# A change to a kernel

A Trainium2 kernel in Tile for eight cores. Each change is traced through the code before it is run; then its result is given, and at the end why.

## The inputs

From the reference program:

~~~python
D_MODEL = 1024
BATCH = 1
SEQ = 256
DEPTH = 2
N_HEADS = 8
HEAD_DIM = 128
N_KV_HEADS = 2
ROPE_FRACTION_DIV = 4
ROPE_THETA = 500000.0
IDX_HEADS = 8
IDX_DIM = 64
TOPK_MAX = 256
Q_BLOCK = 128
CONF_WIDTH = D_MODEL
CONF_KERNEL = 31
SC_WIDTH = D_MODEL
SC_KERNEL = 3
FFN_DIM = 2816
FFN_KERNEL = 3
N_BRANCH = 3
NORM_EPS = 1e-6
Q_COLS = N_HEADS * HEAD_DIM
KV_COLS = N_KV_HEADS * HEAD_DIM
IQ_COLS = IDX_HEADS * IDX_DIM
IK_COLS = IDX_DIM
IW_COLS = IDX_HEADS
A_COLS = 2 * CONF_WIDTH
C_COLS = 3 * SC_WIDTH
G_COLS = N_BRANCH * D_MODEL
_IN_SIZES = (Q_COLS, KV_COLS, KV_COLS, IQ_COLS, IK_COLS, IW_COLS, A_COLS, C_COLS, G_COLS)
N_IN = sum(_IN_SIZES)
IN_SPLITS = tuple(sum(_IN_SIZES[:i + 1]) for i in range(len(_IN_SIZES) - 1))
kernel_name = "hybrid_gated_conformer_dsa_shortconv"
_drawn_inputs = setup_float32
def setup_float32(seed: int = 0) -> dict:
    key = jax.random.key(0)
    ks = jax.random.split(key, 20)
    f32 = jnp.float32
    def nrm(k, shape, scale):
        return jax.random.normal(k, shape, f32) * scale
    L = DEPTH
    return {
        "x": nrm(ks[0], (BATCH, SEQ, D_MODEL), 1.0),
        "norm1_g": 1.0 + nrm(ks[1], (L, D_MODEL), 0.05),
        "w_in": nrm(ks[2], (L, D_MODEL, N_IN), D_MODEL ** -0.5),
        "q_norm_g": 1.0 + nrm(ks[3], (L, HEAD_DIM), 0.05),
        "k_norm_g": 1.0 + nrm(ks[4], (L, HEAD_DIM), 0.05),
        "w_attn_out": nrm(ks[5], (L, Q_COLS, D_MODEL), Q_COLS ** -0.5),
        "conf_conv_w": nrm(ks[6], (L, CONF_KERNEL, CONF_WIDTH), CONF_KERNEL ** -0.5),
        "conf_conv_b": nrm(ks[7], (L, CONF_WIDTH), 0.01),
        "conf_ln_g": 1.0 + nrm(ks[8], (L, CONF_WIDTH), 0.05),
        "conf_ln_b": nrm(ks[9], (L, CONF_WIDTH), 0.01),
        "w_conf_out": nrm(ks[10], (L, CONF_WIDTH, D_MODEL), CONF_WIDTH ** -0.5),
        "sc_conv_w": nrm(ks[11], (L, SC_KERNEL, SC_WIDTH), SC_KERNEL ** -0.5),
        "w_sc_out": nrm(ks[12], (L, SC_WIDTH, D_MODEL), SC_WIDTH ** -0.5),
        "w_o": nrm(ks[13], (L, D_MODEL, D_MODEL), D_MODEL ** -0.5),
        "norm2_g": 1.0 + nrm(ks[14], (L, D_MODEL), 0.05),
        "w_up": nrm(ks[15], (L, D_MODEL, 2 * FFN_DIM), D_MODEL ** -0.5),
        "ffn_conv_w": nrm(ks[16], (L, FFN_KERNEL, 2 * FFN_DIM), FFN_KERNEL ** -0.5),
        "ffn_conv_b": nrm(ks[17], (L, 2 * FFN_DIM), 0.01),
        "w_down": nrm(ks[18], (L, FFN_DIM, D_MODEL), FFN_DIM ** -0.5),
    }
def setup_float32(seed=0):
    import zlib
    import numpy as np
    out = dict(_drawn_inputs(seed))
    spreads = {}
    factors = {'q_norm_g': 6.515,
     'k_norm_g': 6.47,
     'conf_conv_b': 5.057,
     'conf_ln_b': 8.0,
     'ffn_conv_b': 5.096}
    for name, (base, spread) in spreads.items():
        noise = np.random.default_rng([zlib.crc32(name.encode()), seed]).standard_normal(out[name].shape)
        drawn = base * np.exp(spread * noise) if base else spread * noise
        out[name] = __import__('jax').numpy.asarray(drawn.astype(out[name].dtype))
    for name, factor in factors.items():
        out[name] = (out[name] * factor).astype(out[name].dtype)
    return out
def setup_inputs():
    return {k: jnp.asarray(v).astype(jnp.bfloat16) for k, v in setup_float32(0).items()}
~~~

## The kernel

This version passes the check below. Parts that the changes do not touch are left out, as marked.

~~~python
import numpy as np
from concourse import mybir, bass
from concourse.masks import make_identity
bf = mybir.dt.bfloat16
f16 = mybir.dt.float16
f32 = mybir.dt.float32
f32r = mybir.dt.float32r
AF = mybir.ActivationFunctionType
OP = mybir.AluOpType
# ... lines 10 to 16 stand in the diff
    vec = (None, MESH)
    return {
        "w_attn_out": col, "w_conf_out": col, "w_sc_out": col, "w_o": col,
        "w_down": (None, MESH, None),
# ... lines 21 to 23 left out
def _tab(rd):
    pos = np.arange(256, dtype=np.float32)
    f = 500000.0 ** (-np.arange(0, rd, 2, dtype=np.float32) / rd)
    a = (pos[:, None] * f).astype(np.float32)
    return np.cos(a), np.sin(a)
def _consts():
    def tok(a, rep=1):
# ... lines 31 to 42 stand in the diff
    Sn = np.concatenate([-sa, sa], 1).reshape(2, 128, 32)
    rows = []
    for c in range(8):
        h, isk = c % 2, float(c < 4)
        c2 = C[h] if isk else np.ones((128, 32))
        s2 = Sn[h] if isk else np.zeros((128, 32))
        B = isk * EPS + (1 - isk)
        v = np.array([128 ** -0.5, 128 ** -0.5, isk * 128 ** -0.5, EPS, 0, (1 - h) * B, 0, EPS, h * B, isk, 1 - isk])
        rows.append(np.concatenate([C[0], C[1], c2, Sn[0], Sn[1], s2, np.tile(v, (128, 1))], 1))
    return np.ascontiguousarray(np.concatenate(rows, 0).astype(np.float32))
def kernel(tc, ins, outs):
    nc = tc.nc
    G = [list(range(8))]
    out = outs[0]
    V, S, P, T = nc.vector, nc.scalar, nc.gpsimd, nc.tensor
    pid = nc.sync.partition_id()
    ptn = nc.tensor.partition_id()
# ... lines 60 to 66 stand in the diff
        def mmps(dt=f32):
            return pmm.tile([128, 512 if dt == f32 else 1024], dt, name="mm")
        def lgps():
            return plg.tile([128, 512], f32, name="lg")
        def tpps(dt=f32):
            return ptp.tile([128, 512 if dt == f32 else 1024], dt, name="tp")
# ... lines 73 to 78 left out
        def load(dst, src, depth=None):
            i = nc.sync.dma_start(out=dst, in_=src)
# ... lines 81 to 85 left out
            chain.append(i)
            return i
        def small(dst, src):
            nc.sync.dma_start(out=dst, in_=src)
        ones = sb.tile([128, 2], f32, name="ones")
        V.memset(ones[:], 1.0)
        onesr = sb.tile([128, 2], f32r, name="onesr")
        V.tensor_copy(out=onesr[:], in_=ones[:])
        mhalf = sb.tile([128, 4], f32, name="mhalf")
        V.memset(mhalf[:], -0.5)
# ... lines 96 to 98 left out
        identb = sb.tile([128, 128], bf, name="identb")
        V.tensor_copy(out=identb[:], in_=ident)
        ident16 = sb.tile([128, 128], f16, name="ident16")
        V.tensor_copy(out=ident16[:], in_=ident)
        junk = sb.tile([128, 512], f16, name="junk")
        V.memset(junk[:], 0.0)
        xfin = sb.tile([128, 2, 8, 128], bf, name="xfin")
        xt0 = sb.tile([128, 3, 1024], bf, name="wdn")
        xt = xt0[:, 0:2, :]
        hi0 = sb.tile([128, 2, 8, 128], f16, name="dn")[:].rearrange("p b k c -> p (b k c)").rearrange("p (k t) -> p k t", k=8)
        lo0 = sb.tile([128, 6, 3, 128], f16, name="fd")[:].rearrange("p a b c -> p (a b c)")[:, 0:2048].rearrange("p (k t) -> p k t", k=8)
        h0 = sb.tile([128, 8, 258], f16, name="up")[:, :, 0:256]
        for b in range(2):
            load(xt[:, b, :], ins["x"][0][b * 128:(b + 1) * 128, :])
        g1r = sb.tile([16, 128], bf, name="g1r")
        S.dma_start(out=g1r[:], in_=ins["norm1_g"][:, :].rearrange("l (k p) -> (l k) p", p=128))
        warm = sb.tile([128, 2], f32, name="warm")
        S.activation(warm[:], ones[:], AF.Tanh)
# ... lines 117 to 127 stand in the diff
        for l in range(2):
            d = {}
            for n, shp in (("iq", [128, 8, 129]), ("q", [128, 8, 128]), ("kv", [128, 8, 128]), ("C", [128, 8, 8, 128]),
                           ("ao", [128, 8, 128]), ("co", [128, 8, 128]), ("so", [128, 8, 128]),
                           ("wo", [128, 8, 128]), ("up", [128, 8, 2, 352]), ("dn", [128, 3, 1024])):
                d[n] = sb.tile(shp, bf, name=f"w{n}{l}" if n not in ("up", "dn") else f"w{n}")
            W.append(d)
        def wview(ap):
            return ap.rearrange("(k p) c -> p k c", p=128)
        def load_iq(l, dep):
            w_in, d = ins["w_in"][l], W[l]
            load(d["iq"][:, :, 0:64], wview(w_in[:, bass.ds(pid * 64 + 1536, 64)]), dep)
            load(d["iq"][:, :, 64:65], wview(w_in[:, bass.ds(pid + 2112, 1)]), dep)
            load(d["iq"][:, :, 65:129], wview(w_in[:, 2048:2112]), dep)
        def load2(dst, src, dep, qs=(0, 1)):
            for q in qs:
                load(dst[:, 4 * q:4 * q + 4, :], wview(src[512 * q:512 * q + 512, :]), dep)
        def load_qkv(l, dep):
            w_in, d = ins["w_in"][l], W[l]
            load2(d["q"][:], w_in[:, bass.ds(pid * 128, 128)], dep)
            load2(d["kv"][:], w_in[:, bass.ds((pid // 2) * 128 + 1024, 128)], dep)
        def load_c(l, js, dep, qs=(0, 1)):
            for j in js:
                load2(W[l]["C"][:, :, j, :], ins["w_in"][l][:, bass.ds(pid * 128 + 2120 + 1024 * j, 128)], dep, qs)
        OUTW = dict(so="w_sc_out", co="w_conf_out", ao="w_attn_out", wo="w_o")
        def load_o(l, dep, names=("so", "co", "ao", "wo")):
            d = W[l]
            for n in names:
                src = OUTW[n]
                if n == "ao":
                    load(d[n][:], wview(ins[src][l]), dep)
                else:
                    load(d[n][:], ins[src][l].rearrange("(p k) c -> p k c", k=8), dep)
        def load_up(l, dep, qs=(0, 1), hs=(0, 1)):
            d = W[l]
            for q in qs:
                for h in hs:
                    load(d["up"][:, 4 * q:4 * q + 4, h, :],
                         wview(ins["w_up"][l][512 * q:512 * q + 512, bass.ds(pid * 352 + 2816 * h, 352)]), dep)
        def load_dn(l, dep):
            d, wd = W[l], ins["w_down"][l]
            load(d["dn"][:, 0, :], wd[0:128, :], dep)
            load(d["dn"][:, 1, :], wd[128:256, :], dep)
# ... lines 171 to 177 stand in the diff
        mk, nmk = pcc[:, 201:202], pcc[:, 202:203]
        gqb = sb.tile([128, 2, 2, 128], bf, name="gqb")
        small(cst[:], cdram[:, :])
        load_qkv(0, 4)
        small(pcc[:], pdram[bass.ds(pid * 128, 128), :])
# ... lines 183 to 194 stand in the diff
        prmh = sb.tile([128, 10], f32, name="prmh")
        prf = sb.tile([128, 3, 16], f32, name="prf")
        prfh = sb.tile([128, 3, 16], f32, name="prfh")
        g1c = sb.tile([128, 16], f32, name="g1c")
        DG = []
        for l in range(2):
            cd = sb.tile([128, 31, 128], bf, name="cd")
            sd = sb.tile([128, 3, 128], bf, name=f"sd{l}")
            fd = sb.tile([128, 6, 3, 128], bf, name="fd")
            DG.append((cd, sd, fd))
        def diag(l, kind, k, eng="v"):
            cd, sd, fd = DG[l]
# ... lines 207 to 209 left out
            elif kind == "s":
                o, c = sd[:, k, :], prw[:, 62 + l * 3 + k:63 + l * 3 + k]
# ... lines 212 to 216 left out
            if eng != "s":
                (V if eng == "v" else P).tensor_scalar(out=o, in0=idn, scalar1=c, scalar2=None, op0=OP.mult)
            else:
                S.activation(o, idn, AF.Copy, scale=c)
        todo1 = [("c", k) for k in range(31)] + [("s", k) for k in range(3)] + [("f", k) for k in range(18)]
        def diags1(n, eng="v"):
            for _ in range(min(n, len(todo1))):
                diag(1, *todo1.pop(0), eng)
        rx = {}
        for n, shp, dt in (("hi", [128, 8, 256], f16), ("lo", [128, 8, 256], f16), ("h", [128, 8, 256], f16),
# ... lines 227 to 233 left out
        with tc.collective(replica_groups=G, shared_outs=allr, sems=80) as cc:
            semi = [0]
            def xch(dst, src, **pat):
                s = cc.sems[semi[0]]
                semi[0] += 1
                inc = cc.remote_dma_broadcast_einops(dst, src, remote_sem=s, **pat)
# ... lines 240 to 247 left out
            def bs(b):
                return slice(b * 128, (b + 1) * 128)
# ... lines 250 to 296 left out
            tp = tpps(bf)
# ... lines 298 to 311 left out
            for l in range(2):
                w = W[l]
                cd, sd, fd = DG[l]
                X = wk.tile([128, 2, 130], f32, name="X")
# ... lines 316 to 326 left out
                def qmm(n):
                    for _ in range(n):
                        s_, part, k = qlist.pop(0)
# ... lines 330 to 336 left out
                def proj(ps, j, ks=range(8), a="h"):
                    for k in ks:
                        T.matmul(ps[:, 0:256], w["C"][:, k, j, :], act_in[a][:, k, :], start=(k == 0), stop=(k == 7))
                    return ps
                if l == 0:
                    for k in range(9):
                        if k < 8:
                            S.activation(hi0[:, k, :], xTv(k), AF.Copy, scale=g1c[:, k:k + 1])
                            V.scalar_tensor_tensor(out=lo0[:, k, :], in0=xTv(k), scalar=g1c[:, k:k + 1], in1=hi0[:, k, :],
                                                   op0=OP.mult, op1=OP.subtract)
# ... lines 347 to 349 left out
                        if k == 1:
                            S.activation(prw[:], stp[:, 0:68], AF.Copy)
                            S.activation(prwh[:], stp[:, 0:68], AF.Copy, scale=0.5)
# ... lines 353 to 356 left out
                    V.tensor_copy(out=X[:, 0, 0:129], in_=pq[0][:, 0:129])
                    S.activation(X[:, 1, 0:129], pq[1][:, 0:129], AF.Copy)
# ... lines 359 to 362 left out
                else:
# ... lines 364 to 366 left out
                    for b in range(2):
                        for i, p in enumerate(("hi", "lo")):
                            iqmm([(b, p, k) for k in range(8)])
# ... lines 370 to 376 stand in the diff
                t1 = wk.tile([128, 4, 16], f32, name="it1")
                t2 = wk.tile([128, 4, 16], f32, name="it2")
                for q in ((slice(0, 4),) if l == 0 else (slice(0, 2), slice(2, 4))):
                    V.tensor_tensor(out=t1[:, q], in0=X4[:, q, 0:16], in1=CI[:, q], op=OP.mult)
                    V.tensor_tensor(out=t2[:, q, 0:8], in0=X4[:, q, 8:16], in1=SI[:, q, 0:8], op=OP.mult)
                    V.tensor_tensor(out=t2[:, q, 8:16], in0=X4[:, q, 0:8], in1=SI[:, q, 8:16], op=OP.mult)
                    V.tensor_tensor(out=X4[:, q, 0:16], in0=t1[:, q], in1=t2[:, q], op=OP.add)
                iqT = wk.tile([65, 256], f32, name="iqT")
                ikT = wk.tile([64, 256], f32, name="ikT")
                def t_iq():
                    tp0 = tpps()
                    for b in range(2):
                        T.transpose(tp0[0:65, bs(b)], X[:, b, 0:65], ident)
                    tp = tpps()
                    for b in range(2):
                        T.transpose(tp[0:64, bs(b)], X[:, b, 65:129], ident)
                    gi = V.tensor_copy(out=iqT[:], in_=tp0[0:65, 0:256])
                    xch(rx["iq"][:], iqT[:].rearrange("p (s t) -> p s t", s=8), **A2A)
                    return gi, tp
# ... lines 396 to 398 left out
                def e1op():
                    P.tensor_scalar(out=e1[:, 0], in0=cB0, scalar1=ms[:, 0:1], scalar2=None, op0=OP.mult)
                    P.tensor_scalar(out=e1[:, 1], in0=cB1, scalar1=ms[:, 1:2], scalar2=None, op0=OP.mult)
                    P.tensor_tensor(out=e1[:, 0], in0=e1[:, 0], in1=e1[:, 1], op=OP.add)
                thg = wk.tile([128, 256], f32, name="thg")
                if l == 0:
# ... lines 405 to 407 left out
                    for k in (5, 6, 7):
                        P.tensor_tensor(out=h0[:, k, :], in0=hi0[:, k, :], in1=rr[:], op=OP.mult)
                    for s_ in range(2):
                        P.tensor_copy(out=gq3[:, 0, s_, :], in_=gqb[:, 0, 0, :])
                    P.tensor_scalar(out=gq3[:, 0, 2, :], in0=gqb[:, 1, 0, :], scalar1=mk, scalar2=nmk, op0=OP.mult, op1=OP.add)
                    S.activation(identk[:, 0], ident, AF.Copy, scale=mk)
                    S.activation(identk[:, 1], ident, AF.Copy, scale=nmk)
                    S.activation(selneg[:], selneg_f, AF.Copy)
                    P.tensor_copy(out=identk16[:], in_=identk[:])
                    h0op((0, 1, 2, 3, 4))
                    qmm(22)
                else:
                    qmm(8)
                    _, tpk = t_iq()
                    rrev(rrmm(r, mmps()), rr)
                    def hop(b):
                        i = V.scalar_tensor_tensor(out=ho[:, bs(b)], in0=x[:, bs(b)], scalar=prm[:, 1:2], in1=rr[:, bs(b)],
                                                   op0=OP.mult, op1=OP.mult)
                        xch(rx["h"][:, :, bs(b)], ho[:, bs(b)], **AG)
                        return i
# ... lines 428 to 434 stand in the diff
                    V.tensor_tensor(out=tg[:], in0=psg[:, 0:256], in1=rr[:], op=OP.mult)
                    qmm(8)
                e1op()
                apad = wk.tile([128, 286], f16, name="apad")
                P.memset(apad[:, 0:30], 0.0)
                spad = wk.tile([128, 258], f16, name="spad")
                P.memset(spad[:, 0:2], 0.0)
                iqa = rx["iq"]
                iwc = wk.tile([128, 2], f32, name="iwc")
                pss = [lgps(), tpps()]
# ... lines 445 to 447 left out
                def qevac():
                    S.activation(Q[:].rearrange("p a b -> p (a b)"), psq[:, 0:384], AF.Copy)
                tp = tpps()
                for g in range(2):
                    T.matmul(tp[:, g:g + 1], iqa[64:65, 4 * g:4 * g + 4, :], ones[64:65, 0:1], start=True, stop=True)
                S.activation(iwc[:], tp[:, 0:2], AF.Copy)
                for g in range(2):
                    T.matmul(pss[g][:, 0:256], iqa[0:64, 4 * g:4 * g + 4, :], ikT[:], start=True, stop=True)
                rel0 = wk.tile([128, 256], f32, name="rel0")
                rel1 = wk.tile([128, 256], f32, name="rel1")
                V.tensor_scalar(out=rel0[:], in0=pss[0][:, 0:256], scalar1=0.0, scalar2=iwc[:, 0:1], op0=OP.max, op1=OP.mult)
# ... lines 459 to 462 left out
                V.scalar_tensor_tensor(out=rel0[:], in0=rel1[:], scalar=iwc[:, 1:2], in1=rel0[:], op0=OP.mult, op1=OP.add)
                if l == 1:
                    S.activation(thg[:], tg[:], AF.Tanh, scale=0.5)
                    S.activation(thg[:], thg[:], AF.Identity, bias=ones[:, 0:1])
                    qmm(8)
                    qevac()
                    psv = proj(mmps(), 0, range(4))
                else:
                    qmm(len(qlist))
# ... lines 472 to 485 stand in the diff
                else:
                    proj(psv, 0, range(4, 8))
                if l == 0:
                    stp = tpps(bf)
                    T.transpose(stp[:, 0:10], stg2[:], identb[0:10, 0:10])
                ps4 = proj(mmps(), 4)
                cxs = wk.tile([128, 256], f32, name="cxs")
                for s_ in range(3):
# ... lines 494 to 502 stand in the diff
                if l == 1:
                    S.activation(cxs[:], ps4[:, 0:256], AF.Copy)
# ... lines 505 to 511 stand in the diff
                P.tensor_tensor(out=u2[:, :, 0:16], in0=qg[:, :, 16:32], in1=S3[:, :, 0:16], op=OP.mult)
                P.tensor_tensor(out=u2[:, :, 16:32], in0=qg[:, :, 0:16], in1=S3[:, :, 16:32], op=OP.mult)
                P.tensor_tensor(out=qg[:, :, 0:32], in0=u1[:], in1=u2[:], op=OP.add)
                dn1 = wk.tile([128, 3], f32, name="dn1")
                rd = wk.tile([128, 3], f32, name="rd")
                P.tensor_tensor(out=dn1[:], in0=ssn[:], in1=e1[:, 0], op=OP.add)
                P.tensor_tensor(out=rd[:], in0=dn1[:], in1=mhalf[:, 0:3], op=OP.pow)
# ... lines 519 to 523 left out
                idk, idq = (identk, ident) if l == 0 else (identk16, ident16[:])
                def kx():
                    tp = tpps()
                    T.matmul(tp[:, 0:128], kvn[:], idk[:, 0], start=True, stop=False)
                    T.matmul(tp[:, 0:128], idk[:, 1], kvn[:], start=False, stop=True)
                    S.activation(kvx[:], tp[:, 0:128], AF.Copy)
                    xch(kvv[:], kvx[:], **AG)
                def qx():
                    tp = tpps(adt)
                    for b in range(2):
                        T.transpose(tp[:, bs(b)], qn[:, b, :], idq)
                    qi = S.activation(qT[:], tp[:, 0:256], AF.Copy)
# ... lines 536 to 539 left out
                    else:
                        load_o(0, 3, ("so", "co"))
                        small(xow[:], ins["x"][0][:, bass.ds(pid * 128, 128)].rearrange("(b p) c -> p b c", p=128))
                        for k in range(27, 31):
                            diag(0, "c", k, "s")
                S.activation(kvn[:], qg[:, 2, :], AF.Copy, scale=rd[:, 2:3])
                for s_ in range(2):
                    S.activation(qn[:, s_, :], qg[:, s_, :], AF.Copy, scale=rd[:, s_:s_ + 1])
                if l == 0:
                    S.activation(cxs[:], ps4[:, 0:256], AF.Copy)
                    S.activation(prm[:], stp[:, 0:10], AF.Copy)
# ... lines 551 to 561 stand in the diff
                psc = mmps()
# ... lines 563 to 586 stand in the diff
                        T.matmul(tpl[:, 4 * i + 2 * b:4 * i + 2 * b + 2], src[:, bs(b)], onesr[:], start=True, stop=True)
                s4 = wk.tile([128, 4], f32, name="s4")
# ... lines 589 to 668 stand in the diff
                def pv(g, t):
                    po = lgps()
                    for b in range(2):
                        vs = vv[:, 2 * g + b, :] if l == 0 else kvv[:, 4 + 2 * g + b, :]
                        T.matmul(po[:, 0:128], vs, t[:, bs(b)], start=(b == 0), stop=(b == 1))
# ... lines 674 to 693 stand in the diff
                ci = V.scalar_tensor_tensor(out=cfo[:], in0=zt[:], scalar=1.0, in1=zz[:], op0=OP.add, op1=OP.mult)
                xch(rx["cf"][:], cfo[:], **AGP)
                if l == 0:
                    for n, js in ((128, slice(0, 2)), (96, slice(2, 3))):
                        V.tensor_copy(out=prf[0:n, js, :], in_=tpf[0:n, 0:48].rearrange("p (j c) -> p j c", c=16)[:, js, :])
# ... lines 699 to 704 stand in the diff
                gate(0, pg5)
                gate(1, proj(mmps(), 6))
                if l == 0:
                    tp = tpps(bf)
                    for b in range(2):
                        T.transpose(tp[:, bs(b)], xow[:, b, :], identb[:])
                    S.activation(x[:], tp[:, 0:256], AF.Copy)
                xg2 = wk.tile([128, 256], f32, name="xg2")
                g2h = prmh[:, 2 + l:3 + l]
                S.activation(xg2[:], x[:], AF.Copy, scale=prm[:, 2 + l:3 + l])
# ... lines 715 to 722 left out
                pso = mmps()
# ... lines 724 to 726 left out
                V.scalar_tensor_tensor(out=m2[:], in0=th[2][:], scalar=1.0, in1=pso[:, 0:256], op0=OP.add, op1=OP.mult)
                pao = [mmps(), mmps()]
                m1 = wk.tile([128, 256], f32, name="m1")
                for b in range(2):
# ... lines 731 to 734 left out
                    V.scalar_tensor_tensor(out=m1[:, bs(b)], in0=th[1][:, bs(b)], scalar=1.0, in1=pao[b][:, 0:128], op0=OP.add, op1=OP.mult)
                V.tensor_tensor(out=m1[:], in0=m1[:], in1=m2[:], op=OP.add)
                pco = [mmps(), mmps()]
                for b in range(2):
                    for k in range(8):
                        T.matmul(pco[b][:, 0:128], w["co"][:, k, :], rx["cf"][:, k, bs(b)], start=(k == 0), stop=(k == 7))
                m0 = wk.tile([128, 256], f32, name="thg")
                mg = wk.tile([128, 256], f16, name="mg")
                for b in range(2):
                    V.scalar_tensor_tensor(out=m0[:, bs(b)], in0=th[0][:, bs(b)], scalar=1.0, in1=pco[b][:, 0:128], op0=OP.add, op1=OP.mult)
                    gate_on[0] = V.tensor_tensor(out=mg[:, bs(b)], in0=m1[:, bs(b)], in1=m0[:, bs(b)], op=OP.add)
                    xch(rx["m"][:, :, bs(b)], mg[:, bs(b)], **AGP)
                load_up(l, 3, (1,), (1,))
# ... lines 748 to 750 left out
                fo = wk.tile([128, 256], f16, name="fo")
                for b in range(2):
                    ps = mmps()
                    for k in range(8):
                        T.matmul(ps[:, 0:128], w["wo"][:, k, :], rx["m"][:, k, bs(b)], start=(k == 0), stop=(k == 7))
                    V.scalar_tensor_tensor(out=fo[:, bs(b)], in0=ps[:, 0:128], scalar=g2h, in1=xg2[:, bs(b)], op0=OP.mult, op1=OP.add)
                    xch(rx["f"][:, :, bs(b)], fo[:, bs(b)], **AG)
                    V.scalar_tensor_tensor(out=x1[:, bs(b)], in0=ps[:, 0:128], scalar=0.5, in1=x[:, bs(b)], op0=OP.mult, op1=OP.add)
                tps = tpps()
# ... lines 760 to 765 left out
                si = ssq(1, tps, s2)
                xch(rx["st2"][:], s2[:], repeat="R p c -> S p R c")
                gate_on[0] = si
                load_dn(l, 4)
# ... lines 770 to 776 stand in the diff
                up = sb.tile([128, 8, 258], f16, name="up")[:, 0:6, :]
                P.memset(up[:, :, 0:2], 0.0)
                act = wk.tile([128, 3, 256], f16, name="act")
                dn = sb.tile([128, 2, 8, 128], f16, name="dn")
                pu, pc = {}, {}
                def Uh(b, j, h):
                    o, n = FT[j]
                    if h == 0:
                        pu[b, j] = mmps()
                    for k in range(8):
                        i = T.matmul(pu[b, j][0:n, bs(h)], w["up"][:, k, h, o:o + n], rx["f"][:, k, bs(b)], start=(k == 0), stop=(k == 7))
# ... lines 788 to 791 left out
                def E(b, j):
                    n = FT[j][1]
                    V.tensor_tensor(out=up[0:n, j::3, 2 + b * 128:130 + b * 128],
                                    in0=pu[b, j][0:n, 0:256].rearrange("p (h t) -> p h t", h=2),
                                    in1=rr2[0:n, bs(b)].unsqueeze(1).to_broadcast([n, 2, 128]), op=OP.mult)
                def C(b, j):
                    n = FT[j][1]
                    ps = tpps() if j == 2 else lgps()
                    for h in range(2):
                        i = 3 * h + j
                        for k in range(3):
                            T.matmul(ps[0:n, bs(h)], fd[0:n, i, k, 0:n], up[0:n, i, k + b * 128:k + b * 128 + 128],
                                     start=(k == 0), stop=(k == 2))
                    u = wk.tile([128, 256], f32, name="rel0")[:, 0:128] if j == 2 else wk.tile([128, 128], f32, name=f"fu{j}")[:]
                    ut = wk.tile([128, 256], f32, name="rel1")[:, 0:128] if j == 2 else wk.tile([128, 128], f32, name=f"fut{j}")[:]
                    S.activation(ut[0:n, :], ps[0:n, 0:128], AF.Tanh, scale=0.5, bias=prfh[0:n, j, 6 + l:7 + l])
# ... lines 808 to 913 left out
~~~

## The check

Each version is built for the chip and then run in the instruction-level simulator with its race detector on. The run must end, and the outputs must be finite and agree with the reference within bounds. A version can fail by a data race, a semaphore race, a deadlock, NaN or inf, wrong values, a read of memory that it has not written, or a refusal by the build. The simulator fills memory that was never written with NaN and refuses most reads of bytes that still belong to an earlier tile. Tile gives a tile its slot at its first write; tiles of one tag take their slots in the order in which the code first writes them, while other ready work may be reordered; a deadlock over slots is found when the kernel is built.

## Change 1, to the kernel above

~~~diff
--- before.py
+++ after.py
@@ -10,7 +10,10 @@
 AX = mybir.AxisListType
 MESH = ("core_a", "core_b", "hbm")
 EPS = 1e-6
-NEG = -1.0e30
+NEG = -1.0e20
+OUT = -1.0e30
+TIE = 1.0e-37
+MASK = -1.0e25
 FT = [(0, 128), (128, 128), (256, 96)]
 def input_shard_spec():
     col = (None, None, MESH)
@@ -31,12 +34,19 @@
         a = np.stack([a] * rep, 1)
         return a.reshape(2, 128, -1).transpose(1, 0, 2).reshape(128, -1)
     ci, si = _tab(16)
+    z32 = np.zeros((128, 32), np.float32)
     selneg = np.zeros((128, 128), np.float32)
     sel = np.tile(np.eye(32, dtype=np.float32), (4, 1))
-    selneg[:32] = sel.T * NEG
-    cols = [sel,
-            tok(np.concatenate([ci, ci], 1), 2), tok(np.concatenate([-si, si], 1), 2), selneg]
+    selneg[:64] = np.tile(sel.T * MASK, (2, 1))
+    swap = np.zeros((128, 64), np.float32)
+    swap[:64] = np.roll(np.eye(64, dtype=np.float32), 32, 1)
+    cols = [z32, sel, z32,
+            tok(np.concatenate([ci, ci], 1), 2), tok(np.concatenate([-si, si], 1), 2), selneg, swap]
     return np.ascontiguousarray(np.concatenate(cols, 1).astype(np.float32))
+def _causal():
+    t, k = np.arange(256)[:, None], np.arange(256)[None, :]
+    m = np.where(k > t, 1.0, k * TIE).astype(np.float32)
+    return np.ascontiguousarray(m.reshape(8, 32, 2, 128).transpose(0, 2, 1, 3).reshape(512, 128))
 def _percore():
     ca, sa = _tab(32)
     C = np.concatenate([ca, ca], 1).reshape(2, 128, 32)
@@ -60,7 +70,7 @@
     kvoff = nc.s_assert_within((ptn & 1) * 128, 0, 128)
     cdram = nc.inline_tensor(_consts(), name="kconsts")
     pdram = nc.inline_tensor(_percore(), name="kpercore")
-    caus = nc.inline_tensor(np.triu(np.ones((256, 256), np.float32), 1), name="kcausal")
+    caus = nc.inline_tensor(_causal(), name="kcausal")
     with tc.sbuf_pool(name="sb", bufs=1) as sb, tc.sbuf_pool(name="wk", bufs=1) as wk, \
             tc.psum_pool(name="pmm", bufs=4) as pmm, tc.psum_pool(name="plg", bufs=2) as plg, \
             tc.psum_pool(name="ptp", bufs=2) as ptp, tc.manual_schedule():
@@ -117,11 +127,11 @@
         stage = sb.tile([68, 128], bf, name="stage")
         S.dma_start(out=stage[0:62, :], in_=ins["conf_conv_w"][:, :, :].rearrange("l k c -> (l k) c"))
         S.dma_start(out=stage[62:68, :], in_=ins["sc_conv_w"][:, :, :].rearrange("l k c -> (l k) c"))
-        cst = sb.tile([128, 288], f32, name="cst")
-        sel = cst[:, 0:32]
-        CI = cst[:, 32:96].rearrange("p (a b) -> p a b", b=16)
-        SI = cst[:, 96:160].rearrange("p (a b) -> p a b", b=16)
-        selneg_f = cst[0:32, 160:288]
+        cst = sb.tile([128, 416], f32, name="cst")
+        CI = cst[:, 96:160].rearrange("p (a b) -> p a b", b=16)
+        SI = cst[:, 160:224].rearrange("p (a b) -> p a b", b=16)
+        selneg_f = cst[0:64, 224:352]
+        swap = cst[0:64, 352:416]
         stg2 = sb.tile([10, 128], bf, name="stg2")
         stf = sb.tile([16, 352], bf, name="stf")
         W = []
@@ -171,7 +181,7 @@
             load(d["dn"][0:96, 2, :], wd[256:352, :], dep)
         load_iq(0, None)
         pcc = sb.tile([128, 203], f32, name="pcc")
-        cau = sb.tile([32, 256], f32, name="cau")
+        cau = sb.tile([64, 128], f32, name="cau")
         C3 = pcc[:, 0:96].rearrange("p (a b) -> p a b", b=32)
         S3 = pcc[:, 96:192].rearrange("p (a b) -> p a b", b=32)
         cA, cB0, cB1 = pcc[:, 192:195], pcc[:, 195:198], pcc[:, 198:201]
@@ -183,12 +193,12 @@
         load_c(0, (1,), 4)
         small(gqb[:, 0], ins["q_norm_g"][:, :].partition_broadcast(128))
         small(gqb[:, 1], ins["k_norm_g"][:, :].partition_broadcast(128))
-        small(cau[:], caus[bass.ds(pid * 32, 32), :])
+        small(cau[:], caus[bass.ds(pid * 64, 64), :])
         small(stg2[0:2, :], ins["norm1_g"][:, bass.ds(pid * 128, 128)])
         for r_, o in ((2, "norm2_g"), (4, "conf_conv_b"), (6, "conf_ln_g"), (8, "conf_ln_b")):
             small(stg2[r_:r_ + 2, :], ins[o][:, :])
         xow = sb.tile([128, 2, 128], bf, name="xow")
-        selneg = sb.tile([32, 128], bf, name="selneg")
+        selneg = sb.tile([64, 128], bf, name="selneg")
         prw = sb.tile([128, 68], f32, name="prw")
         prwh = sb.tile([128, 68], f32, name="prwh")
         prm = sb.tile([128, 10], f32, name="prm")
@@ -370,7 +380,7 @@
                             if not b and not i:
                                 gate_on[0] = ssq(1, tps, s2)
                                 xch(rx["st"][:], s2[:], repeat="R p c -> S p R c")
-                                load_c(1, (0, 4), 4)
+                                load_c(1, (4, 3), 4)
                                 rcol2(stred2(rx["st"]), ms, r)
                         S.activation(X[:, b, 0:129], pq[b][:, 0:129], AF.Copy)
                 X4 = X[:].rearrange("p t (a b) -> p (t a) b", b=65)
@@ -428,7 +438,7 @@
                     ikop()
                     hop(0)
                     gate_on[0] = hop(1)
-                    load_c(1, (3, 2, 7, 5, 6), 4)
+                    load_c(1, (2, 7, 5, 6), 4)
                     load_o(1, 4, ("so",))
                     psg = proj(mmps(), 1, a="hi")
                     tg = wk.tile([128, 256], f32, name="cxs")
@@ -472,14 +482,29 @@
                     qevac()
                     psg = proj(mmps(), 1, range(4))
                 scs = tpps()
-                T.matmul(scs[0:32, 0:256], sel, rel0[:], start=True, stop=True)
-                Wk = wk.tile([32, 256], f32, name="Wk")
-                V.scalar_tensor_tensor(out=Wk[:], in0=cau[:], scalar=NEG, in1=scs[0:32, 0:256], op0=OP.mult, op1=OP.add)
-                def topk(n):
-                    for _ in range(n):
-                        m8 = wk.tile([32, 8], f32, name="m8")
-                        V.max(out=m8[:], in_=Wk[:])
-                        V.match_replace(out=Wk[:], in_to_replace=m8[:], in_values=Wk[:], imm_value=NEG)
+                for h in range(2):
+                    T.matmul(scs[0:64, 0:128], cst[:, 32 - 32 * h:96 - 32 * h], rel0[:, bs(h)],
+                             start=(h == 0), stop=(h == 1))
+                W0 = wk.tile([64, 128], f32, name="W0")
+                Wk = wk.tile([64, 128], f32, name="Wk")
+                V.scalar_tensor_tensor(out=W0[:], in0=cau[:], scalar=NEG, in1=scs[0:64, 0:128], op0=OP.mult, op1=OP.add)
+                m64 = wk.tile([64, 64], f32, name="m64")
+                def topk(rs):
+                    for r_ in rs:
+                        src = Wk if r_ else W0
+                        m8 = m64[:, 8 * r_:8 * r_ + 8]
+                        V.max(out=m8, in_=src[:])
+                        if r_ < 7:
+                            V.match_replace(out=Wk[:], in_to_replace=m8, in_values=src[:], imm_value=OUT)
+                bad = wk.tile([64, 128], bf, name="bad")
+                def badop():
+                    jp = tpps()
+                    T.matmul(jp[0:64, 0:64], swap, m64[:], start=True, stop=True)
+                    mm = wk.tile([64, 64], f32, name="mm64")
+                    V.tensor_tensor(out=mm[:], in0=m64[:], in1=jp[0:64, 0:64][:, ::-1], op=OP.max)
+                    thr = wk.tile([64, 1], f32, name="thr")
+                    V.tensor_reduce(out=thr[:], in_=mm[:], op=OP.min, axis=AX.X)
+                    V.scalar_tensor_tensor(out=bad[:], in0=W0[:], scalar=thr[:], in1=cau[:], op0=OP.is_lt, op1=OP.max)
                 if l == 0:
                     proj(psg, 1, range(4, 8))
                     psv = proj(mmps(), 0)
@@ -494,9 +519,6 @@
                     S.activation(sqn[:], Q[:, s_, :], AF.Square, scale=cA[:, s_:s_ + 1], accum_out=ssn[:, s_:s_ + 1])
                     if l == 0 and s_ == 0:
                         S.activation(thg[:], psg[:, 0:256], AF.Tanh, scale=0.5)
-                    if l == 1 and s_ == 0:
-                        psvs = wk.tile([128, 256], f32, name="cbs")
-                        S.activation(psvs[:], psv[:, 0:256], AF.Copy)
                 if l == 0:
                     for k in (10, 11, 21, 22, 23):
                         diag(0, "c", k, "s")
@@ -505,7 +527,8 @@
                 qg = wk.tile([128, 3, 128], f32, name="qg")
                 P.tensor_tensor(out=qg[:], in0=Q[:], in1=gq3[:, l], op=OP.mult)
                 if l == 1:
-                    P.tensor_tensor(out=apad[:, 30:286], in0=thg[:], in1=psvs[:], op=OP.mult)
+                    topk(range(1))
+                    V.tensor_tensor(out=apad[:, 30:286], in0=thg[:], in1=psv[:, 0:256], op=OP.mult)
                 u1 = wk.tile([128, 3, 32], f32, name="u1")
                 u2 = wk.tile([128, 3, 32], f32, name="u2")
                 P.tensor_tensor(out=u1[:], in0=qg[:, :, 0:32], in1=C3, op=OP.mult)
@@ -551,11 +574,9 @@
                     S.activation(prmh[:], stp[:, 0:10], AF.Copy, scale=0.5)
                     for k in range(24, 27):
                         diag(0, "c", k, "s")
-                    topk(2)
+                    topk(range(2))
                     V.scalar_tensor_tensor(out=apad[:, 30:286], in0=thg[:], scalar=1.0, in1=psv[:, 0:256], op0=OP.add, op1=OP.mult)
-                topk(6 if l == 0 else 8)
-                bad = wk.tile([32, 256], bf, name="bad")
-                V.scalar_tensor_tensor(out=bad[:], in0=Wk[:], scalar=-1.0e29, in1=cau[:], op0=OP.is_gt, op1=OP.max)
+                topk(range(2 if l == 0 else 1, 8))
                 if l == 0:
                     for k in range(3):
                         diag(0, "s", k, "p")
@@ -563,24 +584,38 @@
                 for k in range(31):
                     if k == (11, 15)[l]:
                         kx()
-                    if k == (15, 20)[l]:
+                    if k == (15, 19)[l]:
                         qx()
+                    if l == 0 and k == 21:
+                        badop()
                     T.matmul(psc[:, 0:256], cd[:, k, :], apad[:, k:k + 256], start=(k == 0), stop=(k == 30))
                 z = wk.tile([128, 256], f32, name="z")
                 zr = wk.tile([128, 256], f32r, name="zr")
                 zq = wk.tile([128, 256], f32r, name="zq")
                 S.activation(zr[:], psc[:, 0:256], AF.Identity, bias=prm[:, 4 + l:5 + l])
                 S.activation(zq[:], psc[:, 0:256], AF.Square, bias=prm[:, 4 + l:5 + l])
-                ps3 = proj(mmps(), 3)
-                V.tensor_tensor(out=spad[:, 2:258], in0=ps3[:, 0:256], in1=cxs[:], op=OP.mult)
+                if l == 0:
+                    ps3 = proj(mmps(), 3)
+                    V.tensor_tensor(out=spad[:, 2:258], in0=ps3[:, 0:256], in1=cxs[:], op=OP.mult)
+                else:
+                    S.activation(z[:], psc[:, 0:256], AF.Identity, bias=prm[:, 4 + l:5 + l])
+                    badop()
                 SC = 128.0 ** -0.5
                 pl = [lgps(), lgps()]
-                def logit(g):
+                def qk(g):
                     T.matmul(pl[g][:, 0:256], qa[:, 4 * g:4 * g + 4, :], kvv[:, 2 * g:2 * g + 2, :], start=True, stop=False)
-                    T.matmul(pl[g][:, 0:256], selneg[:], bad[:], start=False, stop=True)
+                def lmask(g):
+                    for h in range(2):
+                        T.matmul(pl[g][:, bs(h)], selneg[32 * h:32 * h + 32, :], bad[32 * h:32 * h + 32, :], start=False, stop=(h == 1))
                 vv = wk.tile([128, 4, 128], f16, name="vv")
                 if l == 0:
                     P.tensor_copy(out=vv[:], in_=kvv[:, 4:8, :])
+                if l == 1:
+                    qk(0)
+                    qk(1)
+                    ps3 = proj(mmps(), 3, range(4))
+                    lmask(0)
+                    lmask(1)
                 tpl = tpps()
                 for i, src in enumerate((zr, zq)):
                     for b in range(2):
@@ -589,80 +624,82 @@
                 gate_on[0] = S.activation(s4[:], tpl[:, 0:8:2], AF.Copy, scale=1.0 / 1024)
                 xch(rx["ln"][:], s4[:], repeat="R p c -> S p R c")
                 load_o(l, 3, ("ao", "wo") if l == 0 else ("wo",))
-                load_up(l, 3, (0,), (0,) if l == 0 else (0, 1))
+                load_up(l, 3, (0,), (0,))
                 cbs = wk.tile([128, 256], f32, name="cbs")
-                if l == 1:
+                if l == 0:
+                    for g in range(2):
+                        qk(g)
+                        lmask(g)
+                    S.activation(z[:], psc[:, 0:256], AF.Identity, bias=prm[:, 4 + l:5 + l])
+                else:
+                    proj(ps3, 3, range(4, 8))
                     ps2 = proj(mmps(), 2)
-                    S.activation(cbs[:], ps2[:, 0:256], AF.Copy)
-                logit(0)
-                logit(1)
-                S.activation(z[:], psc[:, 0:256], AF.Identity, bias=prm[:, 4 + l:5 + l])
                 lns = wk.tile([128, 4], f32, name="lns")
                 var = wk.tile([128, 2], f32, name="var")
-                lr = wk.tile([128, 4], f32, name="lr")
-                lrh = wk.tile([128, 2, 4], f16, name="lrh")
-                def lnop():
+                mnh = wk.tile([128, 2, 2], f16, name="mnh")
+                rsh = wk.tile([128, 2], f16, name="rsh")
+                def ln_mean():
                     V.tensor_reduce(out=lns[:], in_=rx["ln"][:].rearrange("p r c -> p c r"), op=OP.add, axis=AX.X)
-                    V.tensor_tensor(out=var[:], in0=lns[:, 0:2], in1=lns[:, 0:2], op=OP.mult)
-                    V.tensor_tensor(out=var[:], in0=lns[:, 2:4], in1=var[:], op=OP.subtract)
-                    V.tensor_scalar(out=var[:], in0=var[:], scalar1=0.0, scalar2=EPS, op0=OP.max, op1=OP.add)
-                    P.tensor_tensor(out=lr[:, 0:2], in0=var[:], in1=mhalf[:, 0:2], op=OP.pow)
-                    P.tensor_tensor(out=lr[:, 2:4], in0=lns[:, 0:2], in1=lr[:, 0:2], op=OP.mult)
-                    P.tensor_copy(out=lrh[:, 0, :], in_=lr[:])
-                    P.tensor_tensor(out=lrh[:, 1, :], in0=lr[:], in1=lrh[:, 0, :], op=OP.subtract)
-                if l == 0:
-                    ps2 = proj(mmps(), 2)
-                pcs = mmps()
-                for k in range(3):
-                    T.matmul(pcs[:, 0:256], sd[:, k, :], spad[:, k:k + 256], start=(k == 0), stop=(k == 2))
+                    P.tensor_copy(out=mnh[:, 0], in_=lns[:, 0:2])
+                    P.tensor_tensor(out=mnh[:, 1], in0=lns[:, 0:2], in1=mnh[:, 0], op=OP.subtract)
+                def ln_var(i):
+                    if i == 0:
+                        V.tensor_tensor(out=var[:], in0=lns[:, 0:2], in1=lns[:, 0:2], op=OP.mult)
+                    elif i == 1:
+                        V.tensor_tensor(out=var[:], in0=lns[:, 2:4], in1=var[:], op=OP.subtract)
+                    else:
+                        V.tensor_scalar(out=var[:], in0=var[:], scalar1=0.0, scalar2=EPS, op0=OP.max, op1=OP.add)
+                        P.tensor_tensor(out=rsh[:], in0=var[:], in1=mhalf[:, 0:2], op=OP.pow)
+                pn = [None, None]
                 sco = wk.tile([128, 256], f16, name="sco")
                 th = {}
                 def gate(i, ps):
                     t = wk.tile([128, 256], f32, name=f"gth{i}")
                     S.activation(t[:], ps[:, 0:256], AF.Tanh, scale=0.5)
                     th[i] = t
-                pn = []
-                for g in range(2):
-                    mx = wk.tile([128, 1], f32, name=f"mx{g}")
-                    V.tensor_reduce(out=mx[:], in_=pl[g][:, 0:256], op=OP.max, axis=AX.X)
-                    nmx = wk.tile([128, 1], f32, name=f"nmx{g}")
-                    V.tensor_scalar(out=nmx[:], in0=mx[:], scalar1=-SC, scalar2=None, op0=OP.mult)
-                    pe = wk.tile([128, 256], f32, name=f"pe{g}")
-                    sm = wk.tile([128, 1], f32, name=f"sm{g}")
-                    if g == 0:
-                        lnop()
-                    S.activation(pe[:], pl[g][:, 0:256], AF.Exp, bias=nmx[:], scale=SC, accum_out=sm[:])
-                    pn.append((pe, sm))
-                if l == 0:
-                    S.activation(cbs[:], ps2[:, 0:256], AF.Copy)
+                mxs = [wk.tile([128, 1], f32, name=f"mx{g}") for g in range(2)]
+                nmxs = [wk.tile([128, 1], f32, name=f"nmx{g}") for g in range(2)]
+                ris = [wk.tile([128, 1], f32, name=f"ri{g}") for g in range(2)]
+                sms = [wk.tile([128, 1], f32, name=f"sm{g}") for g in range(2)]
+                pes = [wk.tile([128, 256], f32, name=f"pe{g}") for g in range(2)]
+                pns = [wk.tile([128, 256], f16, name=f"pn{g}") for g in range(2)]
+                def smax(g):
+                    V.tensor_reduce(out=mxs[g][:], in_=pl[g][:, 0:256], op=OP.max, axis=AX.X)
+                def snmx(g):
+                    V.tensor_scalar(out=nmxs[g][:], in0=mxs[g][:], scalar1=-SC, scalar2=None, op0=OP.mult)
+                    S.activation(pes[g][:], pl[g][:, 0:256], AF.Exp, bias=nmxs[g][:], scale=SC, accum_out=sms[g][:])
+                def sri(g):
+                    V.reciprocal(ris[g][:], sms[g][:])
+                def spn(g):
+                    V.tensor_scalar(out=pns[g][:], in0=pes[g][:], scalar1=ris[g][:], scalar2=None, op0=OP.mult)
+                def pcsop():
+                    ps = mmps()
+                    for k in range(3):
+                        T.matmul(ps[:, 0:256], sd[:, k, :], spad[:, k:k + 256], start=(k == 0), stop=(k == 2))
+                    return ps
                 def scop():
                     V.tensor_tensor(out=sco[:], in0=pcs[:, 0:256], in1=cbs[:], op=OP.mult)
                     xch(rx["sc"][:], sco[:], **AGP)
-                if l == 1:
-                    scop()
-                for g in range(2):
-                    pe, sm = pn[g]
-                    ri = wk.tile([128, 1], f32, name=f"ri{g}")
-                    V.reciprocal(ri[:], sm[:])
-                    t = wk.tile([128, 256], f16, name=f"pn{g}")
-                    V.tensor_scalar(out=t[:], in0=pe[:], scalar1=ri[:], scalar2=None, op0=OP.mult)
-                    pn[g] = t
-                    if l == 0 and g == 0:
-                        scop()
+                def meanrep():
+                    for b in range(2):
+                        for p_ in range(2):
+                            T.matmul(prs[:, 256 + b * 128:384 + b * 128], mnh[:, p_, b:b + 1].to_broadcast([128, 128]), ident16[:],
+                                     start=(p_ == 0), stop=(p_ == 1))
+                def z1op():
+                    V.tensor_tensor(out=z1[:], in0=z[:], in1=prs[:, 256:512], op=OP.subtract)
+                def rsrep():
+                    for b in range(2):
+                        T.matmul(prs[:, bs(b)], rsh[:, b:b + 1].to_broadcast([128, 128]), ident16[:], start=True, stop=True)
+                def z2op():
+                    V.tensor_tensor(out=z2[:], in0=z1[:], in1=prs[:, 0:256], op=OP.mult)
+                z1 = wk.tile([128, 256], f32, name="z1")
                 z2 = wk.tile([128, 256], f32, name="z2")
                 zz = wk.tile([128, 256], f32, name="zz")
                 zt = wk.tile([128, 256], f32, name="zr")
-                prs = mmps()
-                def lnrep():
-                    for i in range(4):
-                        for p_ in range(2):
-                            T.matmul(prs[:, i * 128:(i + 1) * 128], lrh[:, p_, i:i + 1].to_broadcast([128, 128]), ident16[:],
-                                     start=(p_ == 0), stop=(p_ == 1))
-                fps = mmps()
                 def t_pn(g):
                     tp = tpps(f16)
                     for b in range(2):
-                        T.transpose(tp[:, bs(b)], pn[g][:, bs(b)], ident16[:])
+                        T.transpose(tp[:, bs(b)], pns[g][:, bs(b)], ident16[:])
                     t = wk.tile([128, 256], f16, name=f"pT{g}")
                     V.tensor_copy(out=t[:], in_=tp[:, 0:256])
                     return t
@@ -674,20 +711,41 @@
                     o = wk.tile([128, 4, 32], f16, name=f"oT{g}")
                     S.activation(o[:].rearrange("p h t -> p (h t)"), po[:, 0:128], AF.Copy)
                     xch(rx["o"][:, g], o[:], repeat="R p h t -> S p R h t")
+                smax(0)
+                snmx(0)
+                smax(1)
+                snmx(1)
+                if l == 1:
+                    V.tensor_tensor(out=spad[:, 2:258], in0=ps3[:, 0:256], in1=cxs[:], op=OP.mult)
+                sri(0)
+                ln_mean()
+                spn(0)
+                ln_var(0)
+                sri(1)
+                ln_var(1)
+                ln_var(2)
+                spn(1)
+                if l == 0:
+                    ps2 = proj(mmps(), 2)
+                S.activation(cbs[:], ps2[:, 0:256], AF.Copy)
                 pT0 = t_pn(0)
-                proj(fps, 7, range(4))
-                lnrep()
+                pcs = pcsop()
+                scop()
+                prs = mmps()
+                meanrep()
                 pT1 = t_pn(1)
+                z1op()
+                fps = proj(mmps(), 7, range(4))
+                rsrep()
+                z2op()
                 pv(0, pT0)
+                pv(1, pT1)
                 proj(fps, 7, range(4, 8))
-                pv(1, pT1)
                 pg5 = proj(mmps(), 5)
                 if l == 0:
                     tpf = tpps(bf)
                     for j, (o, n) in enumerate(FT):
                         T.transpose(tpf[0:n, 16 * j:16 * j + 16], stf[:, o:o + n], identb[0:16, 0:16])
-                V.tensor_tensor(out=z2[:], in0=z[:], in1=prs[:, 0:256], op=OP.mult)
-                V.tensor_tensor(out=z2[:], in0=z2[:], in1=prs[:, 256:512], op=OP.subtract)
                 S.activation(zt[:], z2[:], AF.Tanh, scale=prmh[:, 6 + l:7 + l], bias=prmh[:, 8 + l:9 + l])
                 P.tensor_scalar(out=zz[:], in0=z2[:], scalar1=prmh[:, 6 + l:7 + l], scalar2=prmh[:, 8 + l:9 + l], op0=OP.mult, op1=OP.add)
                 cfo = wk.tile([128, 256], f16, name="cfo")
@@ -699,6 +757,8 @@
                         V.tensor_scalar(out=prfh[0:n, js, :], in0=prf[0:n, js, :], scalar1=0.5, scalar2=None, op0=OP.mult)
                 gate_on[0] = ci
                 if l == 0:
+                    load_up(l, 3, (0,), (1,))
+                else:
                     load_up(l, 3, (0,), (1,))
                 load_up(l, 3, (1,), (0,))
                 gate(2, fps)
@@ -770,7 +830,7 @@
                 if l == 0:
                     load_iq(1, 4)
                     load_qkv(1, 4)
-                    load_c(1, (1,), 4)
+                    load_c(1, (1, 0), 4)
                 ms2 = wk.tile([128, 2], f32, name="ms2")
                 r2 = wk.tile([128, 2], f32, name="r2")
                 rr2 = wk.tile([128, 256], f32, name="rr2")
~~~

### Trace

**Step 1. Hunks in order.**
- Constants: NEG -1e20, OUT -1e30, TIE 1e-37, MASK -1e25.
- `_consts`: zero pads around `sel`, `selneg` on 64 rows, new `swap`. `_causal()` gives [512,128].
- `cst` widens from 288 to 416 columns. `cau` becomes [64,128] and `selneg` [64,128].
- `load_c` chunks of layer 1 are reordered.
- `scs` is folded to 64 partitions. New tags here are `W0`, `m64`, `mm64` and `thr`, and `bad` becomes [64,128]; a new `jp` comes from the tp ring.
- Layer 1: `psvs` is removed and `apad` is made on VectorE from PSUM.
- `qx` moves to k=19, and `badop` is added.
- `logit` is split into `qk` and `lmask`. Two K=32 matmuls per g write bank `pl[g]`.
- LayerNorm is split into mean and rstd. The softmax, `pcs`, `prs` and `fps` are reordered, and `load_up` is split.

**Step 2. Constant columns.** The widths are 32+32+32+64+64+128+64 = 416. CI is 96:160, SI 160:224, `selneg_f` 224:352 and `swap` 352:416, all matching. `tok` gives 2·32 = 64 columns. `_causal` reshapes to (8,32,2,128) and transposes to (core, half, token, key), so core c owns rows 64c to 64c+63, row 32h+t. That agrees with `caus[bass.ds(pid * 64, 64), :]`.

**Step 3. Is `scs` folded correctly?** h=0 uses `cst[:, 32:96]` = [sel, zeros], so rows 0-31 get keys 0-127. h=1 uses `cst[:, 0:64]` = [zeros, sel], so rows 32-63 get keys 128-255. Only h=0 has start; the second matmul adds. Both have K=128 and both write `scs[0:64, 0:128]`. Correct.

**Step 4. Top-k.** r_=0 reads `W0`, fills `m64[:,0:8]` and writes `Wk`. r_=3 reads `Wk` and fills 24:32. r_=7 fills 56:64 and skips the replace. `Wk` is written before its first read. Each half has 128 entries, so 64 removals never expose OUT. Future keys are exactly -1e20, because a score is absorbed at that size. For zero scores the term is -k·1e-17, which favours the low index. `swap` maps row p to (p+32)%64. The maximum of list A[i] and the reversed list B[63-i] is the top 64 of the union, and its minimum is the 64th value. A row with fewer than 64 valid keys gets -1e20, and `OP.max` with `cau` still masks the future keys. At a kept key `bad` is at most about 2.6e-35; times -1e25 that is about -2.6e-10. The values hold.

**Step 5. Operand legality.** `mm` takes one SBUF input and one PSUM input. `bad` has `W0` and `cau` in SBUF, both from partition 0. `m64` is an fp32 moving operand of K=64. The reversed slice `[:, ::-1]` is a -1 element step on a read; that the slicing syntax accepts it is assumed. `rsh` is f16 written by GpSimd into SBUF. No GpSimd operand is in PSUM; the removed copy `psvs` was needed only while GpSimd made `apad`, and VectorE can read `psv`.

**Step 6. PSUM slots, mm ring of 4.** In layer 1 `psv` is released by the `apad` op before the convolution. `ps4` goes by `cxs`, and `psc` by `zr`, `zq` and `z`, with `z` now ahead of `badop`. `ps3` and `ps2` are then live. `ps3` ends at `spad`, `ps2` at `cbs` and `pcs` at `scop`; `prs`, `fps`, `pg5` and the gate-6 tile make four. In layer 0 `ps3` ends at once. No circular wait shows.

**Step 7. tp and lg rings.** `scs` waits for the score readers. `jp` at k=21 or after `zq` waits for older tp tiles, whose readers on ScalarE and VectorE come earlier in the code. PE at k=21 waits for VectorE's `topk`, which needs only `scs` and `psv`. `po` for g waits for `smax(g)` and the exp, both traced before `pv`. No cycle.

**Step 8. Loads.** Layer 1 C chunks: (1,0), (4,3), (2,7,5,6) cover 0-7 once. `load_up` for layer 1 covers (0,0), (0,1), (1,0) and later (1,1). Chunks 3 and 0 arrive before their projections.

**Step 9. LayerNorm.** `meanrep` writes `prs[:, 256:512]` as hi plus lo. Each b finishes its two matmuls before the next start clears the bank's bits. `z1op` reads before `rsrep` reuses the bank, and two engines on one bank are serialized. (z-mean)·rstd replaces z·rstd-mean·rstd. f16 rstd costs about 5e-4 relative, which is small. All `prs` matmuls have K=128.

**Step 10. Is `lmask` ordered within its bank?** The lines are `T.matmul(pl[g][:, bs(h)], selneg[32 * h:32 * h + 32, :], bad[32 * h:32 * h + 32, :], start=False, stop=(h == 1))`. For g=0, h=0 the operands are partitions 0-31, K=32, M=128: row tile 0. For h=1 they are partitions 32-63: row tile 32. Outputs are columns 0:128 and 128:256 of `pl[0]`, all 128 partitions, one 2 KiB bank, all four quadrants. For g=1 the same pair occurs in `pl[1]`. The old code had one mask matmul from rows 0-31 per bank.

The two instructions are neighbours on TensorE with nothing between them. The Trainium skill's TensorE page says that matmuls in distinct row groups run concurrently, starting about 4 ns apart. Completion in program order does not keep their writes apart. Its PSUM page states that two TensorE writes from different row tiles of one tiling mode into one bank × quadrant raise PSUM_COLLISION, at four or more fp32 columns per matmul; here both have K=32 and M=128, and there are 128 columns. Disjoint columns do not help, since the conflict is by bank. Does the framework close it? It gives two TensorE instructions queue order only, and across row tiles that does not suffice. Both `bad` halves come from one VectorE op, so no semaphore separates the second from the first.

**Step 11. Similar pairs elsewhere.** `iqa[64:65]` (row 64) writes `tp`, and the next matmuls on rows 0-63 write `pss[g]`, other banks. `lmask(0)` h=1 followed by `lmask(1)` h=0 changes bank. `qk` before `lmask` uses all 128 rows and so overlaps every row group. Only the pair inside `lmask` is exposed. The `stop` on h=1 alone changes nothing in the accumulate bits.

**Step 12. Forecast.** Values, slots, loads and shapes are expected to hold. The one fault found is the h=0/h=1 pair in `lmask`, present on both layers and all cores and met first in layer 0: two row tiles writing one PSUM bank with nothing ordering them. The expected failure is a PSUM bank conflict. The remaining doubt is whether the check models row-tile concurrency; if it does not, the version probably passes.

Verdict before the run: it fails with a data race (chance of passing: 39 in 100).

### Result

The version failed with a data race.

~~~text
concourse.bass_interp.WorkerRaceCondition: Worker process crashed during simulation: 1 (exit code 1), 4 (exit code 1), 5 (exit code 1), 6 (exit code 1), 7 (exit code 1)
Worker 1 raised bass_rust.PsumBankConflict: PSUM bank conflict (core 0): PE WRITE(lg_639) and the earlier PE WRITE(lg_639) both use PSUM bank 4, partitions 0-31, and nothing orders them: the earlier instruction is PE instruction #360 and engine PE is only synchronized with PE instructions through #337. PSUM collision: two Tensor Engine matmuls from different row tiles (stationary operands at SBUF partitions 0 and 32, tiling mode 32x128) write the same PSUM bank quadrant (partitions 0-127 and 0-127) without ordering. The PE array runs different row tiles of one tiling mode concurrently; on trn2 [cut]
Prior Instruction I-657 :  PE Matmult wait:S[DVE_88]>=51 out=[dt.float32@lg_639_set:[[512, 128], [1, 128]]] in=[dt.bfloat16@bad_487_set:[[128, 32], [1, 128]], dt.bfloat16@selneg_192_set:[[128, 32], [1, 128]]] start_tensor_calc=False stop_tensor_calc=False tile_size=(32, 128) tile_position=(0, 0) ldweights=False  layer=timed_kernel
Current Instruction I-658 :  PE Matmult out=[dt.float32@lg_639_set+128:[[512, 128], [1, 128]]] in=[dt.bfloat16@bad_487_set+4096:[[128, 32], [1, 128]], dt.bfloat16@selneg_192_set+4096:[[128, 32], [1, 128]]] start_tensor_calc=False stop_tensor_calc=True tile_size=(32, 128) tile_position=(32, 0) ldweights=False  update:S[PE_88]+=3 layer=timed_kernel
Prior Instruction Traceback:
File "kernel.py", line 632, in kernel
lmask(g)
File "kernel.py", line 609, in lmask
T.matmul(pl[g][:, bs(h)], selneg[32 * h:32 * h + 32, :], bad[32 * h:32 * h + 32, :], start=False, stop=(h == 1))
~~~

## Trying a fix

Step 10 found this fault. I-657 and I-658 are its h=0 and h=1 `lmask` matmuls, PSUM bank 4, row tiles at partitions 0 and 32, mode 32x128; the message is cut after "on trn2". A repair can give both key halves one row tile: one K=64 matmul over a block-diagonal `bad`.

~~~diff
--- before.py
+++ after.py
@@ -497,5 +497,6 @@
                         if r_ < 7:
                             V.match_replace(out=Wk[:], in_to_replace=m8, in_values=src[:], imm_value=OUT)
-                bad = wk.tile([64, 128], bf, name="bad")
+                bad = wk.tile([64, 256], bf, name="rel1")
+                V.memset(bad[:], 0.0)
                 def badop():
                     jp = tpps()
@@ -505,5 +506,8 @@
                     thr = wk.tile([64, 1], f32, name="thr")
                     V.tensor_reduce(out=thr[:], in_=mm[:], op=OP.min, axis=AX.X)
-                    V.scalar_tensor_tensor(out=bad[:], in0=W0[:], scalar=thr[:], in1=cau[:], op0=OP.is_lt, op1=OP.max)
+                    for h in range(2):
+                        hp = slice(32 * h, 32 * h + 32)
+                        V.scalar_tensor_tensor(out=bad[hp, bs(h)], in0=W0[hp, :], scalar=thr[hp, :], in1=cau[hp, :],
+                                               op0=OP.is_lt, op1=OP.max)
                 if l == 0:
                     proj(psg, 1, range(4, 8))
@@ -606,6 +610,5 @@
                     T.matmul(pl[g][:, 0:256], qa[:, 4 * g:4 * g + 4, :], kvv[:, 2 * g:2 * g + 2, :], start=True, stop=False)
                 def lmask(g):
-                    for h in range(2):
-                        T.matmul(pl[g][:, bs(h)], selneg[32 * h:32 * h + 32, :], bad[32 * h:32 * h + 32, :], start=False, stop=(h == 1))
+                    T.matmul(pl[g][:, 0:256], selneg[:], bad[:], start=False, stop=True)
                 vv = wk.tile([128, 4, 128], f16, name="vv")
                 if l == 0:
~~~

One mask matmul per `pl[g]` leaves no row-tile pair; `qk` before it covers all rows. Zero blocks times -1e25 add zero, so each key half keeps its own mask. `bad` takes the `rel1` slot, read last before the memset and, in printed lines, next written in the FFN, so no space is added; a use in left-out lines is unlikely. The larger doubt is a fault in layer 1 or in the values, which the crash hid. Chance of passing: 77 in 100.

The patched version passed the check.

The run confirms that with one K=64 mask matmul per `pl[g]` the conflict is gone and the values hold; the patched version was not run on a chip. The patch cures the fault. The bank 4 of the message is a PSUM bank, and one row tile for both halves is not the only possible repair: writes to different banks, or a semaphore wait between the two, would also keep them apart. It gives up the two K=32 matmuls, and VectorE now runs a memset and two compares in place of one. That left-out lines do not use `rel1` in between was a guess, and no run tested that hunk alone. The printed code shows no other place to mend.

## Why change 1 failed

The rule is in the Trainium skill's PSUM page: two TensorE writes from different row tiles of one tiling mode into one bank × quadrant collide. Tile leaves two TensorE instructions in queue order only. Before the change each bank had one mask matmul, from rows 0-31, so no second row tile wrote beside it. On trn2 that page has such a pair raise PSUM_COLLISION, so the fault is real on the chip.

The trace in hindsight. The forecast before the first run was right, and step 10 decided it. The doubt in step 12 whether the check models row-tile concurrency is settled: it does. Step 7's "whose readers on ScalarE and VectorE come earlier in the code" was not fully shown by printed lines. Its "needs only `scs` and `psv`" is too narrow: the ops around `topk` on VectorE also read `cau` and `thg`. Both are made without waiting for `badop`, so its conclusion stands. Step 5 assumed that the reversed slice is accepted; the patched version keeps it and passes, so it is accepted. Step 4's "64 removals" is miscounted: `match_replace` runs only for `r_ < 7`, so 56 entries per half are replaced by OUT and 64 maxima are taken; its conclusion stands.

To carry over. When a matmul is split so that its pieces take operands from different row tiles of one tiling mode, such as K of 32 at partitions 0 and 32, check whether pieces that nothing orders write the same PSUM bank and quadrant. Disjoint columns and TensorE queue order do not separate them.
